# A change to a kernel

A Trainium2 kernel in Tile for eight cores. Each change is traced through the code before it is run; then its result is given, and at the end why.

## The inputs

From the reference program:

~~~python
D_MODEL = 1024
BATCH = 1
SEQ = 512
DEPTH = 2
N_META = 16
N_A = DEPTH // 2
N_B = DEPTH - N_A
N_HEADS = 8
HEAD_DIM = D_MODEL // N_HEADS
D_FF = 2816
CONV_WIDTH = 3
BLOCK = 128
PAD = (-N_META) % BLOCK
LN_EPS = 1e-5
DEEPNORM_ALPHA = (2 * DEPTH) ** 0.25
DEEPNORM_BETA = (8 * DEPTH) ** -0.25
NEG_INF = -1e30
kernel_name = "yoco_shortconv_fox_macaron_deepnorm"
_drawn_inputs = setup_float32
def setup_float32(seed: int = 0) -> dict:
    key = jax.random.key(0)
    ks = jax.random.split(key, 20)
    f32 = jnp.float32
    def nrm(k, shape, scale):
        return jax.random.normal(k, shape, f32) * scale
    d_s = D_MODEL ** -0.5
    f_s = D_FF ** -0.5
    x = nrm(ks[0], (BATCH, SEQ, D_MODEL), 1.0)
    meta = nrm(ks[1], (N_META, D_MODEL), 1.0)
    ffn1_wg = nrm(ks[2], (DEPTH, D_MODEL, D_FF), d_s)
    ffn1_wu = nrm(ks[3], (DEPTH, D_MODEL, D_FF), d_s)
    ffn1_wd = nrm(ks[4], (DEPTH, D_FF, D_MODEL), f_s * DEEPNORM_BETA)
    ffn2_wg = nrm(ks[5], (DEPTH, D_MODEL, D_FF), d_s)
    ffn2_wu = nrm(ks[6], (DEPTH, D_MODEL, D_FF), d_s)
    ffn2_wd = nrm(ks[7], (DEPTH, D_FF, D_MODEL), f_s * DEEPNORM_BETA)
    ln_gain = 1.0 + nrm(ks[8], (DEPTH, 3, D_MODEL), 0.02)
    ln_bias = nrm(ks[9], (DEPTH, 3, D_MODEL), 0.02)
    conv_w_in = nrm(ks[10], (N_A, D_MODEL, 3 * D_MODEL), d_s)
    conv_w = nrm(ks[11], (N_A, CONV_WIDTH, D_MODEL), CONV_WIDTH ** -0.5)
    conv_w_out = nrm(ks[12], (N_A, D_MODEL, D_MODEL), d_s * DEEPNORM_BETA)
    w_k = nrm(ks[13], (D_MODEL, D_MODEL), d_s)
    w_v = nrm(ks[14], (D_MODEL, D_MODEL), d_s * DEEPNORM_BETA)
    w_f = nrm(ks[15], (D_MODEL, N_HEADS), d_s * 0.5)
    kv_w = jnp.concatenate([w_k, w_v, w_f], axis=1)
    f_bias = 3.0 + nrm(ks[16], (N_HEADS,), 0.5)
    attn_w_q = nrm(ks[17], (N_B, D_MODEL, D_MODEL), d_s)
    attn_w_o = nrm(ks[18], (N_B, D_MODEL, D_MODEL), d_s * DEEPNORM_BETA)
    return {"x": x, "meta": meta,
            "ffn1_wg": ffn1_wg, "ffn1_wu": ffn1_wu, "ffn1_wd": ffn1_wd,
            "ffn2_wg": ffn2_wg, "ffn2_wu": ffn2_wu, "ffn2_wd": ffn2_wd,
            "ln_gain": ln_gain, "ln_bias": ln_bias,
            "conv_w_in": conv_w_in, "conv_w": conv_w, "conv_w_out": conv_w_out,
            "kv_w": kv_w, "f_bias": f_bias,
            "attn_w_q": attn_w_q, "attn_w_o": attn_w_o}
def setup_float32(seed=0):
    import zlib
    import numpy as np
    out = dict(_drawn_inputs(seed))
    spreads = {}
    factors = {'meta': 10.935, 'f_bias': 26.624, 'attn_w_q': 2.986}
    for name, (base, spread) in spreads.items():
        noise = np.random.default_rng([zlib.crc32(name.encode()), seed]).standard_normal(out[name].shape)
        drawn = base * np.exp(spread * noise) if base else spread * noise
        out[name] = __import__('jax').numpy.asarray(drawn.astype(out[name].dtype))
    for name, factor in factors.items():
        out[name] = (out[name] * factor).astype(out[name].dtype)
    return out
def setup_inputs():
    return {k: jnp.asarray(v).astype(jnp.bfloat16) for k, v in setup_float32(0).items()}
~~~

## The kernel

This version passes the check below.

~~~python
from concourse import mybir
import concourse.bass as bass
from concourse.masks import make_identity, make_causal_mask
CORES = ("core_a", "core_b", "hbm")
def input_shard_spec():
    return {
        "ffn1_wg": (None, None, CORES),
        "ffn1_wu": (None, None, CORES),
        "ffn1_wd": (None, CORES, None),
        "ffn2_wg": (None, None, CORES),
        "ffn2_wu": (None, None, CORES),
        "ffn2_wd": (None, CORES, None),
        "conv_w": (None, None, CORES),
        "conv_w_out": (None, CORES, None),
        "attn_w_q": (None, None, CORES),
        "attn_w_o": (None, CORES, None),
        "f_bias": (CORES,),
    }
GROUPS = [list(range(8))]
ALPHA = 4.0 ** 0.25
EPS = 1e-5
FT = ((0, 128), (128, 128), (256, 96))
SEED = -1.8343391965361263e-20
C3, CA, CB, CC = -0.31380043, 2.525840348338506, -1.675495131029699, 2.764005295886142
DG = ((0, 3), (3, 6), (6, 8))
NCH = 4
T0 = (0, 144, 272, 400)
NS = (144, 128, 128, 128)
NT0 = (18, 16, 16, 16)
KT = [(0, 16), (16, 144), (144, 272), (272, 400), (400, 528)]
BANKS = {"mm": 5, "ln": 2, "tr": 1}
LOAD_START = 15.0
LOAD_DUTY = 0.42
WARM = 0.7
NSEMS = 88
def RS(li, c):
    return False
def PR(li, c):
    return -(li * 4 + c)
class Plan:
    COLL = (0.65, 0.35)
    def __init__(self):
        self.ops = []
        self.last_w = {}
        self.readers = {}
        self.cur = 0
    def bank(self, kind):
        return {"kind": kind, "ops": [], "tile": None}
    def op(self, eng, dur, fn, r=(), w=(), b=(), prio=None, table=None, release=0.0, kind=None):
        i = len(self.ops)
        deps = set()
        for k in r:
            deps |= self.last_w.get(k, set())
            self.readers.setdefault(k, set()).add(i)
        for k in w:
            deps |= self.last_w.get(k, set()) | self.readers.get(k, set())
            self.last_w[k] = {i}
            self.readers[k] = set()
        deps.discard(i)
        for x in b:
            x["ops"].append(i)
        engs = (eng,) if isinstance(eng, str) else eng
        self.ops.append(dict(i=i, engs=engs, dur=dur, fn=fn, deps=deps, b=b, prio=self.cur if prio is None else prio, table=table, release=release, kind=kind, w=list(w)))
        return i
    @staticmethod
    def lat(a, e, b):
        if a["kind"] == "coll":
            return Plan.COLL[1]
        if a["kind"] == "rs":
            return 2.3
        if a["kind"] == "load":
            return 1.0
        if b["kind"] == "rs":
            return 0.25
        pre = Plan.COLL[0] if b["kind"] == "coll" else 0.15
        if e == "PE":
            return 0.0 if "PE" in b["engs"] else 0.2
        return pre
    def schedule(self):
        ops = self.ops
        n = len(ops)
        succ = [[] for _ in range(n)]
        for o in ops:
            for d in o["deps"]:
                succ[d].append(o["i"])
        tail = [0.0] * n
        for o in reversed(ops):
            i = o["i"]
            tail[i] = o["dur"] + max([Plan.lat(o, o["engs"][0], ops[s]) + tail[s] for s in succ[i]], default=0.0)
        pending = [len(o["deps"]) for o in ops]
        ready = [o["release"] for o in ops]
        free = {"PE": 0.0, "DVE": 0.0, "ACT": 0.0, "POOL": 0.0, "DMA": 0.0, "NET": 0.0}
        table = None
        slots = {k: [0.0] * c for k, c in BANKS.items()}
        left = {}
        cand = set(o["i"] for o in ops if not o["deps"])
        end = [0.0] * n
        start = [0.0] * n
        placed = [None] * n
        def alloc_at(o):
            t = 0.0
            for x in o["b"]:
                if "slot" not in x:
                    f = [s for s in slots[x["kind"]] if s is not None]
                    if not f:
                        return None
                    t = max(t, min(f))
            return t
        done = 0
        while done < n:
            opts = []
            for i in cand:
                o = ops[i]
                a = alloc_at(o)
                if a is None:
                    continue
                for e in o["engs"]:
                    t = max(ready[i], free[e], a)
                    opts.append((t, e, i))
            assert opts, "no operation can run"
            t0 = min(t for t, _, _ in opts)
            best = min((x for x in opts if x[0] <= t0 + 1e-9), key=lambda x: (-ops[x[2]]["prio"], -tail[x[2]], x[2]))
            t, e, i = best
            o = ops[i]
            cand.discard(i)
            dur = o["dur"]
            if e == "ACT" and o["table"] is not None and table not in o["table"]:
                table = o["table"][0]
                dur += 1.3
            for x in o["b"]:
                if "slot" not in x:
                    s = min((s for s in range(len(slots[x["kind"]])) if slots[x["kind"]][s] is not None), key=lambda s: slots[x["kind"]][s])
                    x["slot"] = s
                    slots[x["kind"]][s] = None
                    x["left"] = len(x["ops"])
                    x["end"] = 0.0
            start[i], end[i], placed[i] = t, t + dur, e
            free[e] = t + dur
            for x in o["b"]:
                x["left"] -= 1
                x["end"] = max(x["end"], t + dur + 0.2)
                if x["left"] == 0:
                    slots[x["kind"]][x["slot"]] = x["end"]
            for s in succ[i]:
                pending[s] -= 1
                ready[s] = max(ready[s], end[i] + Plan.lat(o, e, ops[s]))
                if pending[s] == 0:
                    cand.add(s)
            done += 1
        self.start, self.end, self.placed = start, end, placed
        return sorted(range(n), key=lambda i: (start[i], i))
def kernel(tc, ins, outs):
    nc = tc.nc
    bf = mybir.dt.bfloat16
    f32 = mybir.dt.float32
    i32 = mybir.dt.int32
    A = mybir.ActivationFunctionType
    Op = mybir.AluOpType
    X = mybir.AxisListType.X
    V = nc.vector
    S = nc.scalar
    G = nc.gpsimd
    out = outs[0]
    class PE:
        last = None
        def matmul(self, *a, **k):
            self.last = nc.tensor.matmul(*a, **k)
        def transpose(self, *a, **k):
            self.last = nc.tensor.transpose(*a, **k)
    T = PE()
    SYNC = mybir.DependencyInfo(mybir.DependencyClass.Sync, mybir.DependencyReason.DATA)
    RSQ = (
        (3, 2, SEED, 2, Op.mult, Op.mult, ("r",), "r2"),
        (4, 3, SEED, 1, Op.mult, Op.mult, ("r2", "v"), "w"),
        (6, 4, CB, 4, Op.add, Op.mult, ("w",), "q"),
        (7, 4, -CA, 2, Op.add, Op.mult, ("w", "r"), "f"),
        (5, 6, CC, 7, Op.add, Op.mult, ("q", "f"), "rs"),
    )
    P = Plan()
    op = P.op
    def mmt(n, cols):
        return n * max(0.027, cols * 0.000514)
    def vt_(cols, rate=0.96):
        return 0.065 + cols / rate / 1000
    with (
        tc.tile_pool(name="w", bufs=1) as wp,
        tc.tile_pool(name="act", bufs=1) as ap,
        tc.tile_pool(name="ps", bufs=1, space=bass.MemoryType.PSUM) as pp,
    ):
        made = {}
        def at(shape, dt, name):
            if name not in made:
                made[name] = ap.tile(shape, dt, name=name)
            return made[name]
        banks = {k: [pp.tile([128, 8, 128], bf, name=f"tr{i}") if k == "tr" else pp.tile([128, 512], f32, name=f"{k}{i}") for i in range(c)]
                 for k, c in BANKS.items()}
        def B(x):
            return banks[x["kind"]][x["slot"]]
        pid = nc.sync.partition_id()
        pidg = nc.gpsimd.partition_id()
        def evac(dst, src, eng):
            if eng == "ACT":
                S.copy(dst, src)
            else:
                V.tensor_copy(dst, src)
        EV = ("ACT", "DVE")
        load_clock = [0.0]
        def load(key, us, dst, src, late=True):
            rel = 1.2
            if late:
                rel = LOAD_START + load_clock[0] / LOAD_DUTY
                load_clock[0] += us
            i = op("DMA", us, lambda e: nc.sync.dma_start(out=dst(), in_=src()), w=[key], kind="load", release=rel)
            P.ops[i]["prio"] = -100 - i / 1000
            P.ops[i]["late"] = late
        xs = wp.tile([128, 4, 1024], bf, name="xs")
        xm = wp.tile([16, 1024], bf, name="xm")
        lnp_raw = wp.tile([48, 2, 128], bf, name="lnp_raw")
        cw_raw = wp.tile([128, 3], bf, name="cw_raw")
        fb_raw = wp.tile([128, 1], bf, name="fb_raw")
        W = {}
        def load_w(name, l, cols, late=True, key=None):
            t = wp.tile([128, 8, cols], bf, name=f"{name}_{l}")
            src = lambda: ins[name][l].rearrange("(k p) f -> p k f", p=128)
            n = 2 if cols > 128 else 1
            for a in range(n):
                ks = slice(a * 8 // n, (a + 1) * 8 // n)
                load((name, l, a), cols * 8 / 1310 / n, lambda ks=ks: t[:, ks], lambda ks=ks: src()[:, ks], late)
            return t, [(name, l, a) for a in range(n)]
        def load_wd(name, l, late=True):
            t = wp.tile([128, 3, 1024], bf, name=f"{name}_{l}")
            load((name, l, 0), 1.58, lambda: t[:, 0:2], lambda: ins[name][l, 0:256].rearrange("(k p) d -> p k d", p=128), late)
            load((name, l, 1), 0.6, lambda: t[0:96, 2], lambda: ins[name][l, 256:352], late)
            return t, [(name, l, 0), (name, l, 1)]
        def load_cols(name, src, offs, tot):
            t = wp.tile([128, 8, tot], bf, name=name)
            b = 0
            for i, (o, n) in enumerate(offs):
                load((name, i), 1.46 if n > 1 else 0.45, lambda b=b, n=n: t[:, :, b:b + n],
                     lambda o=o, n=n: src.rearrange("(k p) c -> p k c", p=128)[:, :, bass.ds(pid * n + o, n)])
                b += n
            return t, [(name, i) for i in range(len(offs))]
        def load_row(name):
            t = wp.tile([128, 1024], bf, name="r_" + name)
            load((name, 0), 0.8, lambda: t[:], lambda: ins[name][0])
            return t, [(name, 0)]
        def xload(c):
            load(("xs", c), 0.78, lambda: xs[:, c], lambda: ins["x"][0, c * 128:(c + 1) * 128], False)
        load(("xm",), 0.09, lambda: xm[:], lambda: ins["meta"][:, :], False)
        xload(0)
        W["g", 0, 1] = load_w("ffn1_wg", 0, 352, False)
        xload(1)
        W["u", 0, 1] = load_w("ffn1_wu", 0, 352, False)
        load(("lnp0",), 0.07, lambda: lnp_raw[:, 0], lambda: ins["ln_gain"][:, :, :].rearrange("l s (k p) -> (l s k) p", p=128), False)
        load(("lnp1",), 0.07, lambda: lnp_raw[:, 1], lambda: ins["ln_bias"][:, :, :].rearrange("l s (k p) -> (l s k) p", p=128), False)
        xload(2)
        W["d", 0, 1] = load_wd("ffn1_wd", 0, False)
        xload(3)
        load(("cw_raw",), 0.17, lambda: cw_raw[:], lambda: ins["conv_w"][0].rearrange("j c -> c j"), False)
        load(("fb_raw",), 0.06, lambda: fb_raw[:], lambda: ins["f_bias"][None, :].to_broadcast([128, 1]), False)
        wcin, wcin_k = load_cols("wcin", ins["conv_w_in"][0], ((1024, 128), (2048, 128), (0, 128)), 384)
        wcout, wcout_k = load_row("conv_w_out")
        for s in ("g", "u"):
            W[s, 0, 2] = load_w("ffn2_w" + s, 0, 352)
        W["d", 0, 2] = load_wd("ffn2_wd", 0)
        wkv, wkv_k = load_cols("wkv", ins["kv_w"], ((0, 128), (1024, 128), (2048, 1)), 257)
        for s in ("g", "u"):
            W[s, 1, 1] = load_w("ffn1_w" + s, 1, 352)
        W["d", 1, 1] = load_wd("ffn1_wd", 1)
        wq, wq_k = load_w("attn_w_q", 0, 128)
        wo, wo_k = load_row("attn_w_o")
        for s in ("g", "u"):
            W[s, 1, 2] = load_w("ffn2_w" + s, 1, 352)
        W["d", 1, 2] = load_wd("ffn2_wd", 1)
        ident = wp.tile([128, 128], bf, name="ident")
        make_identity(nc, ident[:])
        onesd = wp.tile([128, 128], bf, name="onesd")
        V.memset(onesd[:], 1.0 / 1024)
        gexp = wp.tile([128, 2, 48, 18], bf, name="gexp")
        cdiag = wp.tile([128, 3, 128], bf, name="cdiag")
        cmask = wp.tile([128, 128], bf, name="cmask")
        utri = wp.tile([128, 128], f32, name="utri")
        onesf = wp.tile([128, 128], f32, name="onesf")
        ones3 = wp.tile([3, 128], bf, name="ones3")
        fg = wp.tile([128, 6, 5], f32, name="fg")
        pre = wp.tile([128, 6], f32, name="pre")
        fc = wp.tile([128, 5, 3], bf, name="fc")
        fb = wp.tile([128, 1], f32, name="fb")
        ubuf = wp.tile([128, 2 + 528], bf, name="ubuf")
        lng = wp.tile([128, 2, 48], bf, name="lng")
        cw = wp.tile([128, 3], f32, name="cw")
        s5 = wp.tile([1, 1], bf, name="s5")
        kT = wp.tile([128, 528], bf, name="kT")
        vt = wp.tile([128, 5, 128], bf, name="vt")
        ct = wp.tile([3, 528], bf, name="ct")
        op("ACT", 0.06, lambda e: S.activation(s5[0:1, 0:1], ident[0:1, 0:1], A.Silu), w=["s5"], table=("silu",))
        wb = P.bank("mm")
        for _ in range(7):
            op("PE", 0.43, lambda e: [T.matmul(B(wb)[:, 0:128], lhsT=onesd[:], rhs=onesd[:], start=True, stop=True) for _ in range(4)], b=[wb], release=0.8)
        def setup():
            x = P.bank("tr")
            def tr(e):
                for j in range(2):
                    T.transpose(B(x)[:, j, 0:48], lnp_raw[:, j], ident[0:48, 0:48])
            op("PE", 0.15, tr, r=[("lnp0",), ("lnp1",)], w=["lngp"], b=[x])
            op("DVE", 0.2, lambda e: V.tensor_copy(lng[:], B(x)[:, 0:2, 0:48]), r=["lngp"], w=["lng"], b=[x])
            for li in range(6):
                for j in range(2):
                    op("POOL", 0.35, lambda e, j=j, li=li: G.tensor_copy(
                        gexp[:, j, li * 8:(li + 1) * 8], lng[:, j, li * 8:(li + 1) * 8].unsqueeze(2).to_broadcast([128, 8, 18])),
                        r=["lng"], w=[("gexp", j, li)])
                if li == 0:
                    op("POOL", 0.2, lambda e: G.tensor_copy(cw[:], cw_raw[:]), r=[("cw_raw",)], w=["cw"])
                    def cd(e):
                        G.memset(ubuf[:, 0:2], 0.0)
                        for j in range(3):
                            G.tensor_scalar(out=cdiag[:, j], in0=ident[:], scalar1=cw[:, j:j + 1], scalar2=None, op0=Op.mult)
                    op("POOL", 1.0, cd, r=["cw"], w=["cdiag"])
            def rest(e):
                make_causal_mask(nc, cmask[:], -1e30)
                G.memset(onesf[:], 1.0)
                G.memset(utri[:], 1.0)
                G.affine_select(out=utri[:], in_=utri[:], compare_op=Op.is_ge, fill=0.0, base=0, pattern=[[1, 128]], channel_multiplier=-1)
                G.memset(ones3[:], 1.0)
                G.memset(fg[:, 0], 1e30)
                G.memset(pre[:, 0:1], 0.0)
                G.tensor_copy(fb[:], fb_raw[:])
            op("POOL", 4.0, rest, r=[("fb_raw",)], w=["consts"])
        def transpose_in(c, dst, parts):
            for src, key, lo, n in parts:
                x = P.bank("tr")
                def tr(e, src=src, n=n, x=x):
                    for k in range(8):
                        T.transpose(B(x)[:, k, 0:n], src[:, k * 128:(k + 1) * 128], ident[0:n, 0:n])
                op("PE", 0.53 if n > 16 else 0.22, tr, r=[key], w=[("trx", c, lo)], b=[x])
                for a in (0, 4):
                    op(EV, vt_(4 * n), lambda e, a=a, lo=lo, n=n, x=x: evac(dst[:, a:a + 4, lo:lo + n], B(x)[:, a:a + 4, 0:n], e),
                       r=[("trx", c, lo)], w=[("h", c, a, lo)], b=[x])
        class Rows:
            def __init__(self, tile, flat, keys, lo=0):
                self.tile, self.flat, self.lo, self.keys = tile, flat, lo, keys
            def rhs(self, k):
                return self.tile[:, k, self.lo:] if self.flat else self.tile[:, :, k, :]
        def mm8(x, lo, n, lhs, h, rows=128):
            def f(e):
                for k in range(8):
                    T.matmul(B(x)[0:rows, lo:lo + n], lhsT=lhs(k), rhs=h.rhs(k), start=(k == 0), stop=(k == 7))
            return f
        def down(c, li, wfn, wk, rhs, rk, ks, N, nt):
            part = at([128, 64 * NT0[c]], bf, f"part{c}")[:, 0:64 * nt].rearrange("p (s k t) -> p s k t", s=8, k=8)
            for gi, (d0, d1) in enumerate(DG):
                x = P.bank("mm")
                def mm(e, d0=d0, d1=d1, x=x):
                    for d in range(d0, d1):
                        for i, (k, kn) in enumerate(ks):
                            T.matmul(B(x)[:, (d - d0) * N:(d - d0 + 1) * N], lhsT=wfn(k, kn, d), rhs=rhs[0:kn, k], start=(i == 0), stop=(i == len(ks) - 1))
                op("PE", mmt((d1 - d0) * len(ks), N), mm, r=wk + rk, w=[("dn", c, gi)], b=[x])
                op(EV, vt_((d1 - d0) * N), lambda e, d0=d0, d1=d1, x=x: evac(
                    part[:, :, d0:d1].rearrange("p s d t -> p d s t"),
                    B(x)[:, 0:(d1 - d0) * N].rearrange("p (d s t) -> p d s t", s=8, t=nt), e),
                    r=[("dn", c, gi)], w=[("part", c, gi)], b=[x])
            return part
        def ffn(c, li, l, s, h, N, nt):
            P.cur = PR(li, c)
            (wg, wgk), (wu, wuk), (wd, wdk) = W["g", l, s], W["u", l, s], W["d", l, s]
            act = at([128, 3, N], bf, f"act{c}_{N}")
            sg = at([128, 3, N], bf, f"sg{c}_{N}")
            th = at([128, 3, N], f32, f"th{c % 2}") if l == 1 else None
            for w, wk, nm in ((wg, wgk, "g"), (wu, wuk, "u")):
                x = P.bank("mm")
                for i, (f0, fn) in enumerate(FT):
                    op("PE", mmt(8, N), mm8(x, i * N, N, lambda k, w=w, f0=f0, fn=fn: w[:, k, f0:f0 + fn], h, fn),
                       r=wk + h.keys, w=[("p" + nm, c, i)], b=[x])
                for pi, (p, a, b) in enumerate(((128, 0, 2), (96, 2, 3))):
                    cols = (b - a) * N
                    pk = [("p" + nm, c, i) for i in range(a, b)]
                    src = lambda x=x, p=p, a=a, b=b: B(x)[0:p, a * N:b * N]
                    fl = lambda t, p=p, a=a, b=b: t[0:p, a:b].rearrange("p a n -> p (a n)")
                    if nm == "u":
                        op("DVE", vt_(cols), lambda e, src=src, fl=fl: V.scalar_tensor_tensor(
                            out=fl(act), in0=fl(sg), scalar=0.5 if l == 0 else 0.25, in1=src(), op0=Op.mult, op1=Op.mult),
                            r=pk + [("sg", c, pi)], w=[("act", c, pi)], b=[x])
                    elif l == 0:
                        op("ACT", 0.06 + cols / 1200, lambda e, src=src, fl=fl: S.activation(fl(sg), src(), A.Silu),
                           r=pk, w=[("sg", c, pi)], b=[x], table=("silu",))
                    else:
                        op("ACT", 0.06 + cols / 1200, lambda e, src=src, fl=fl: S.activation(fl(th), src(), A.Tanh, scale=0.5),
                           r=pk, w=[("th", c % 2, pi)], b=[x], table=("silu", "exp"))
                        op("DVE", vt_(cols), lambda e, src=src, fl=fl: V.scalar_tensor_tensor(
                            out=fl(sg), in0=fl(th), scalar=1.0, in1=src(), op0=Op.add, op1=Op.mult),
                            r=pk + [("th", c % 2, pi)], w=[("sg", c, pi)], b=[x])
            return down(c, li, lambda k, kn, d: wd[0:kn, k, d * 128:(d + 1) * 128], wdk, act, [("act", c, 0), ("act", c, 1)],
                        [(i, fn) for i, (_, fn) in enumerate(FT)], N, nt)
        def exchange(c, nt, dst, src, r, w, tile, part=None, **pat):
            sem = sems.pop()
            rs = "reduce" in pat
            def go(e):
                inc = cc.remote_dma_broadcast_einops(dst(), src(), remote_sem=sem, **pat)
                cc.wait_inc(sem, inc, acquire=[tile[:]], acquire_for_writing=[part] if rs else [])
            if not rs:
                op("DMA", 0.82 if nt == 18 else 0.73, go, r=r, w=w, kind="coll")
                return
            told = sems.pop()
            word = FLAGS[c]
            def tell(e):
                inc = cc.remote_dma_broadcast_einops(word[:, :, :], part[:, 0, 0, 0:1], remote_sem=told, repeat="R p f -> S p R f")
                cc.wait_inc(told, inc, acquire=[word[:], part])
            op("DMA", 0.05, tell, r=r, w=[("word", c)], kind="coll")
            op("NET", 0.05, go, r=r + [("word", c)], w=w + r, kind="rs")
        def reduce_ln(c, li, part, nt, hres, hk, final=False):
            n = 8 * nt
            yy = at([128, 8, 2, nt], bf, f"yy{c}_{nt}")
            y = yy[:, :, 0]
            x = P.bank("ln")
            pk = [("part", c, g) for g in range(3)]
            if RS(li, c):
                recv = RSUM[c]
                exchange(c, nt, lambda: recv[:, 0:n], lambda: part.rearrange("p s k t -> p (s k t)"), pk, [("rsum", c)], recv, part,
                         reduce="R p (S f) -> S p f", op=Op.add)
                op("DVE", vt_(n), lambda e: V.scalar_tensor_tensor(
                    out=y, in0=hres, scalar=ALPHA, in1=recv[:, 0:n].rearrange("p (k t) -> p k t", k=8), op0=Op.mult, op1=Op.add),
                   r=[("rsum", c), hk], w=[("y", c)])
            else:
                recv = RECV[c]
                exchange(c, nt, lambda: recv[:, :, 0:n], lambda: part.rearrange("p s k t -> p s (k t)"), pk, [("recv", c)], recv,
                         rearrange="R p S f -> S p R f")
                def sm8(e):
                    for r in range(8):
                        T.matmul(B(x)[:, 0:n], lhsT=ident[:], rhs=recv[:, r, 0:n], start=(r == 0), stop=(r == 7))
                op("PE", mmt(8, n), sm8, r=[("recv", c)], w=[("sum", c)], b=[x])
                op("DVE", vt_(n), lambda e: V.scalar_tensor_tensor(
                    out=y, in0=hres, scalar=ALPHA, in1=B(x)[:, 0:n].rearrange("p (k t) -> p k t", k=8), op0=Op.mult, op1=Op.add),
                   r=[("sum", c), hk], w=[("y", c)], b=[x])
            def sq(e):
                if e == "ACT":
                    S.activation(yy[:, :, 1], y, A.Square)
                else:
                    V.tensor_tensor(out=yy[:, :, 1], in0=y, in1=y, op=Op.mult)
            op(("DVE", "ACT"), vt_(n, 1.9), sq, r=[("y", c)], w=[("y2", c)])
            st = lambda a, b: B(x)[:, 160 + a * nt:160 + b * nt]
            def stats(e):
                for k in range(8):
                    T.matmul(st(0, 2), lhsT=onesd[:], rhs=yy[:, k].rearrange("p a t -> p (a t)"), start=(k == 0), stop=(k == 7))
            op("PE", mmt(8, 2 * nt), stats, r=[("y", c), ("y2", c)], w=[("st", c)], b=[x])
            sm = at([128, 8, nt], f32, f"sm{c}_{nt}")
            bc = lambda a: a.unsqueeze(1).to_broadcast([128, 8, nt])
            z = at([128, 2, 8, nt], bf, f"z{c}_{nt}")
            gk = lambda j: gexp[:, j, li * 8:(li + 1) * 8, 0:nt]
            K = lambda *a: [("lnk", c) + (i,) for i in a]
            op("ACT", 0.07, lambda e: S.activation(sm[:, 0], st(0, 1), A.Square), r=[("st", c)], w=K("m2"), b=[x])
            op("DVE", 0.09, lambda e: V.scalar_tensor_tensor(out=sm[:, 1], in0=st(1, 2), scalar=EPS, in1=sm[:, 0], op0=Op.add, op1=Op.subtract),
               r=[("st", c)] + K("m2"), w=K("v"), b=[x])
            op("DVE", vt_(n), lambda e: V.tensor_tensor(out=z[:, 0], in0=y, in1=bc(st(0, 1)), op=Op.subtract), r=[("st", c), ("y", c)], w=K("z0"), b=[x])
            op("DVE", 0.085, lambda e: V.tensor_scalar(out=sm[:, 2].bitcast(i32), in0=sm[:, 1].bitcast(i32), scalar1=1, scalar2=-1,
                                                      op0=Op.logical_shift_right, op1=Op.bitwise_xor), r=K("v"), w=K("r"))
            op("DVE", vt_(n, 1.9), lambda e: V.tensor_tensor(out=z[:, 1], in0=z[:, 0], in1=gk(0), op=Op.mult), r=K("z0") + [("gexp", 0, li)], w=K("z1"))
            for o_, a, sc, b, p0, p1, rr, ww in RSQ:
                op("DVE", 0.09, lambda e, o_=o_, a=a, sc=sc, b=b, p0=p0, p1=p1: V.scalar_tensor_tensor(
                    out=sm[:, o_], in0=sm[:, a], scalar=sc, in1=sm[:, b], op0=p0, op1=p1), r=K(*rr), w=K(ww))
            zr = at([128, 8, nt], bf, f"zr{c}_{nt}")
            op("DVE", vt_(n), lambda e: V.scalar_tensor_tensor(out=zr[:], in0=bc(sm[:, 5]), scalar=SEED * C3, in1=z[:, 1], op0=Op.mult, op1=Op.mult),
               r=K("rs", "z1"), w=K("zr"))
            if not final:
                hs = at([128, 8, nt], bf, f"hs{c}_{li % 2}_{nt}")
                op("DVE", vt_(n, 1.9), lambda e: V.tensor_tensor(out=hs[:], in0=zr[:], in1=gk(1), op=Op.add),
                   r=K("zr") + [("gexp", 1, li)], w=[("hs", c, li % 2)])
                return hs
            o = at([128, nt, 4, 2], bf, f"of{c}")
            op("DVE", vt_(n), lambda e: V.tensor_tensor(out=o[:].rearrange("p t k j -> p (k j) t"), in0=zr[:], in1=gk(1), op=Op.add),
               r=K("zr") + [("gexp", 1, li)], w=[("o", c)])
            return o
        def gather(c, li, hs, nt, flat=False):
            if flat:
                hT = HFLAT[c]
                dst, pat = hT[:].rearrange("p k (r t) -> p k r t", r=8), "R p k t -> S p k R t"
                key = ("hF", c)
            else:
                hT = HT[c, li % 2]
                dst, pat = hT[:, :, :, 0:nt], "R p k t -> S p R k t"
                key = ("hT", c, li % 2)
            exchange(c, nt, lambda: dst, lambda: hs[:], [("hs", c, li % 2)], [key], hT, repeat=pat)
            return Rows(hT if flat or nt == NT0[c] else hT[:, :, :, 0:nt], flat, [key])
        def conv(c, li, h, N, nt):
            P.cur = PR(li, c)
            t0 = T0[c]
            sb = at([128, 2, N], bf, f"cv{c}")
            xs_ = [P.bank("mm") for _ in range(3)]
            for j in range(3):
                op("PE", mmt(8, N), mm8(xs_[j], 0, N, lambda k, j=j: wcin[:, k, j * 128:(j + 1) * 128], h), r=[wcin_k[j]] + h.keys, w=[("cp", c, j)], b=[xs_[j]])
                if j == 1:
                    op("DVE", vt_(N), lambda e: V.tensor_tensor(out=ubuf[:, 2 + t0:2 + t0 + N], in0=sb[:, 0], in1=B(xs_[1])[:, 0:N], op=Op.mult),
                       r=[("cs", c, 0), ("cp", c, 1)], w=[("ub", c)], b=[xs_[1]])
                else:
                    op(EV, vt_(N), lambda e, j=j: evac(sb[:, j // 2], B(xs_[j])[:, 0:N], e), r=[("cp", c, j)], w=[("cs", c, j // 2)], b=[xs_[j]])
            x = P.bank("mm")
            def taps(e):
                for j in range(3):
                    T.matmul(B(x)[:, 0:N], lhsT=cdiag[:, j], rhs=ubuf[:, t0 + j:t0 + j + N], start=(j == 0), stop=(j == 2))
            op("PE", mmt(3, N), taps, r=["cdiag", ("ub", c)] + ([("ub", c - 1)] if c else []), w=[("cy", c)], b=[x])
            zc = at([128, 1, N], bf, f"zc{c}")
            op("DVE", vt_(N), lambda e: V.tensor_tensor(out=zc[:, 0], in0=sb[:, 1], in1=B(x)[:, 0:N], op=Op.mult), r=[("cs", c, 1), ("cy", c)], w=[("zc", c)], b=[x])
            return down(c, li, lambda k, kn, d: wcout[:, d * 128:(d + 1) * 128], wcout_k, zc, [("zc", c)], [(0, 128)], N, nt)
        def kv(c, h, N):
            P.cur = PR(2.6, c)
            x = P.bank("mm")
            op("PE", mmt(8, N), mm8(x, 0, N, lambda k: wkv[:, k, 0:128], h), r=[wkv_k[0]] + h.keys, w=[("pk", c)], b=[x])
            op(EV, vt_(N), lambda e: evac(kT[:, T0[c]:T0[c] + N], B(x)[:, 0:N], e), r=[("pk", c)], w=[("kT", c)], b=[x])
            tiles = [(0, 0, 16), (1, 16, 144)] if c == 0 else [(c + 1, 0, 128)]
            for j, a, b in tiles:
                y = P.bank("mm")
                def mm(e, a=a, b=b, y=y):
                    for k in range(8):
                        T.matmul(B(y)[0:b - a, 0:129], lhsT=h.tile[:, k, a:b], rhs=wkv[:, k, 128:257], start=(k == 0), stop=(k == 7))
                op("PE", mmt(8, 129), mm, r=wkv_k[1:] + h.keys, w=[("pv", j)], b=[y])
                op("DVE", 0.07, lambda e, a=a, b=b, j=j, y=y: V.tensor_scalar(
                    out=fg[0:b - a, 0, j:j + 1], in0=B(y)[0:b - a, 128:129], scalar1=fb[0:b - a, 0:1], scalar2=None, op0=Op.add),
                   r=[("pv", j), "consts"], w=[("fcol", j)], b=[y])
                op(EV, vt_(128), lambda e, a=a, b=b, j=j, y=y: evac(vt[0:b - a, j], B(y)[0:b - a, 0:128], e), r=[("pv", j)], w=[("vt", j)], b=[y])
        def forget(j0, j1):
            n = j1 - j0
            t = fg[:, :, j0:j1]
            x, y = P.bank("mm"), P.bank("tr")
            F = lambda *a: [("f", i, j0) for i in a]
            op("DVE", 0.08, lambda e: V.scalar_tensor_tensor(out=t[:, 1], in0=t[:, 0], scalar=-1.0, in1=t[:, 0], op0=Op.mult, op1=Op.max),
               r=[("fcol", j) for j in range(j0, j1)], w=F(1))
            op("ACT", 0.1, lambda e: S.activation(t[:, 2], t[:, 1], A.Exp, scale=-1.0), r=F(1), w=F(2), table=("exp",))
            def y0(e):
                V.tensor_scalar(out=t[:, 3], in0=t[:, 2], scalar1=-0.306852819, scalar2=1.0, op0=Op.mult, op1=Op.add)
                V.tensor_tensor(out=t[:, 3], in0=t[:, 3], in1=t[:, 2], op=Op.mult)
            op("DVE", 0.3, y0, r=F(2), w=F(3))
            op("ACT", 0.1, lambda e: S.activation(t[:, 1], t[:, 3], A.Exp), r=F(3), w=F(1, 8), table=("exp",))
            def halley(e):
                V.scalar_tensor_tensor(out=t[:, 4], in0=t[:, 2], scalar=1.0, in1=t[:, 1], op0=Op.add, op1=Op.subtract)
                V.scalar_tensor_tensor(out=t[:, 5], in0=t[:, 2], scalar=1.0, in1=t[:, 1], op0=Op.add, op1=Op.add)
                V.reciprocal(t[:, 5], t[:, 5])
                V.scalar_tensor_tensor(out=t[:, 3], in0=t[:, 0], scalar=0.0, in1=t[:, 3], op0=Op.min, op1=Op.subtract)
                V.scalar_tensor_tensor(out=t[:, 4], in0=t[:, 4], scalar=-2.0, in1=t[:, 5], op0=Op.mult, op1=Op.mult)
                V.tensor_tensor(out=t[:, 4], in0=t[:, 4], in1=t[:, 3], op=Op.add)
            op("DVE", 1.1, halley, r=F(2, 3, 8), w=F(4))
            op("DVE", 0.08, lambda e: V.tensor_tensor_scan(out=pre[:, j0 + 1:j1 + 1], data0=onesf[:, 0:n], data1=t[:, 4], initial=pre[:, j0:j0 + 1], op0=Op.mult, op1=Op.add),
               r=F(4) + ["consts", ("pre", j0)], w=[("pre", j1)])
            def cum(e):
                T.matmul(B(x)[:, j0:j1], lhsT=utri[:], rhs=t[:, 4], start=True, stop=False)
                T.matmul(B(x)[:, j0:j1], lhsT=onesf[:], rhs=pre[:, j0:j1], start=False, stop=True)
            op("PE", 0.5, cum, r=["consts", ("pre", j1)] + F(4), w=F(5), b=[x])
            def chain(e):
                ps = B(x)[:, j0:j1]
                V.tensor_scalar(out=fc[:, j0:j1, 0], in0=ps, scalar1=-1.0, scalar2=None, op0=Op.mult)
                V.scalar_tensor_tensor(out=t[:, 5], in0=ps, scalar=-1.0, in1=fc[:, j0:j1, 0], op0=Op.mult, op1=Op.subtract)
                V.tensor_copy(fc[:, j0:j1, 1], t[:, 5])
                V.tensor_tensor(out=fc[:, j0:j1, 2], in0=t[:, 5], in1=fc[:, j0:j1, 1], op=Op.subtract)
            op("DVE", 0.8, chain, r=F(5), w=F(6), b=[x])
            def tr(e):
                for j in range(j0, j1):
                    T.transpose(B(y)[0:3, j - j0], fc[:, j], ident[:])
            op("PE", 0.07 * n, tr, r=F(6), w=F(7), b=[y])
            def out_(e):
                a = j0
                if j0 == 0:
                    V.tensor_copy(ct[:, 0:16], B(y)[0:3, 0, 0:16])
                    a = 1
                V.tensor_copy(ct[:, KT[a][0]:KT[j1 - 1][1]].rearrange("p (j t) -> p j t", t=128), B(y)[0:3, a - j0:n])
            op("DVE", vt_(128 * n) + (0.08 if j0 == 0 else 0), out_, r=F(7), w=[("ct", j) for j in range(j0, j1)], b=[y])
        def attn(c, li, h, nt):
            P.cur = PR(li, c)
            N = 128
            x = P.bank("mm")
            op("PE", mmt(8, N), mm8(x, 0, N, lambda k: wq[:, k], h), r=wq_k + h.keys, w=[("pq", c)], b=[x])
            qT = at([128, N], bf, f"qT{c}")
            op("ACT", 0.17, lambda e: S.mul(qT[:], B(x)[:, 0:N], 128.0 ** -0.5), r=[("pq", c)], w=[("qT", c)], b=[x])
            nj = c + 2
            nk = KT[nj - 1][1]
            groups = [list(range(nj))] if c < 3 else [[0, 1, 2], [3, 4]]
            sm = at([128, 8], f32, f"am{c}")
            p = at([128, 528], bf, f"p{c}")
            scs = []
            for gi, js in enumerate(groups):
                sc = P.bank("mm")
                lo, hi = KT[js[0]][0], KT[js[-1]][1]
                def score(e, sc=sc, lo=lo, hi=hi, js=js):
                    T.matmul(B(sc)[:, 0:hi - lo], lhsT=qT[:], rhs=kT[:, lo:hi], start=True, stop=False, skip_group_check=True)
                    T.matmul(B(sc)[:, 0:hi - lo], lhsT=ones3[:], rhs=ct[:, lo:hi], start=False, stop=js[-1] != nj - 1, skip_group_check=True)
                    if js[-1] == nj - 1:
                        T.matmul(B(sc)[:, hi - lo - 128:hi - lo], lhsT=ident[:], rhs=cmask[:], start=False, stop=True, skip_group_check=True)
                op("PE", mmt(1, 2 * (hi - lo)) + 0.27, score, r=[("qT", c), "consts"] + [("ct", j) for j in js] + [("kT", max(0, j - 1)) for j in js], w=[("sc", c, gi)], b=[sc])
                op("DVE", vt_(hi - lo), lambda e, sc=sc, lo=lo, hi=hi, gi=gi: V.tensor_reduce(
                    out=sm[:, gi:gi + 1], in_=B(sc)[:, 0:hi - lo], axis=X, op=Op.max, negate=True), r=[("sc", c, gi)], w=[("mx", c, gi)], b=[sc])
                scs.append((sc, lo, hi))
            two = len(groups) == 2
            mk = [("mx", c, 0)]
            if two:
                op("DVE", 0.07, lambda e: V.tensor_tensor(out=sm[:, 2:3], in0=sm[:, 0:1], in1=sm[:, 1:2], op=Op.min), r=[("mx", c, 0), ("mx", c, 1)], w=[("mx", c, 2)])
                mk = [("mx", c, 2)]
            nmax = sm[:, 2:3] if two else sm[:, 0:1]
            for gi, (sc, lo, hi) in enumerate(scs):
                op("ACT", 0.1 + (hi - lo) / 1200, lambda e, sc=sc, lo=lo, hi=hi, gi=gi: S.activation(
                    p[:, lo:hi], B(sc)[:, 0:hi - lo], A.Exp, bias=nmax, accum_out=sm[:, 3 + gi:4 + gi]), r=mk + [("sc", c, gi)], w=[("p", c, gi)], b=[sc], table=("exp",))
            pk = [("p", c, gi) for gi in range(len(groups))]
            def norm(e):
                if two:
                    V.tensor_tensor(out=sm[:, 5:6], in0=sm[:, 3:4], in1=sm[:, 4:5], op=Op.add)
                V.reciprocal(sm[:, 6:7], sm[:, 5:6] if two else sm[:, 3:4])
                V.tensor_scalar(out=p[:, 0:nk], in0=p[:, 0:nk], scalar1=sm[:, 6:7], scalar2=None, op0=Op.mult)
            op("DVE", 0.75 if two else 0.5, norm, r=pk, w=[("pn", c)])
            t = P.bank("tr")
            pT = at([128, 5, 128], bf, f"pT{c}")
            def tr(e):
                for j in range(nj):
                    a, b = KT[j]
                    T.transpose(B(t)[0:b - a, j], p[:, a:b], ident[:])
            op("PE", mmt(nj, 128) + 0.2, tr, r=[("pn", c)], w=[("pt", c)], b=[t])
            op("ACT", 0.17, lambda e: S.copy(pT[0:16, 0], B(t)[0:16, 0]), r=[("pt", c)], w=[("pT", c, 0)], b=[t])
            op("DVE", vt_(128 * (nj - 1)), lambda e: V.tensor_copy(pT[:, 1:nj], B(t)[:, 1:nj]), r=[("pt", c)], w=[("pT", c, 1)], b=[t])
            po = P.bank("mm")
            def pv(e):
                for j in range(nj):
                    kn = KT[j][1] - KT[j][0]
                    T.matmul(B(po)[:, 0:128], lhsT=vt[0:kn, j], rhs=pT[0:kn, j], start=(j == 0), stop=(j == nj - 1))
            op("PE", mmt(nj, 128) + 0.2, pv, r=[("pT", c, 0), ("pT", c, 1)] + [("vt", j) for j in range(nj)], w=[("po", c)], b=[po])
            oT = at([128, 1, N], bf, f"oT{c}")
            op(EV, vt_(128), lambda e: evac(oT[:, 0], B(po)[:, 0:128], e), r=[("po", c)], w=[("oT", c)], b=[po])
            return down(c, li, lambda k, kn, d: wo[:, d * 128:(d + 1) * 128], wo_k, oT, [("oT", c)], [(0, 128)], N, nt)
        def emit(c, o):
            t = P.bank("tr")
            def tr(e):
                for j in range(2):
                    T.transpose(B(t)[0:64, j], o[:, :, :, j].rearrange("p t k -> p (t k)"), ident[:])
            op("PE", 0.13, tr, r=[("o", c)], w=[("ot", c)], b=[t])
            osb = at([64, 2, 128], bf, f"osb{c}")
            op(EV, vt_(256), lambda e: evac(osb[:], B(t)[0:64, 0:2], e), r=[("ot", c)], w=[("osb", c)], b=[t])
            od = OD[c]
            odv = od[0:64].rearrange("p k n -> p (k n)")[:, 0:2048].rearrange("p (r f) -> p r f", r=8)
            exchange(c, 16, lambda: odv, lambda: osb[:].rearrange("p j f -> p (j f)"), [("osb", c)], [("od", c)], od, repeat="R p f -> S p R f")
            outs_.append(lambda e: nc.sync.dma_start(
                out=out[0, c * 128:(c + 1) * 128].rearrange("(r t) (k f) -> (t k) r f", r=8, k=4), in_=odv))
        CS = range(NCH)
        RECV = [wp.tile([128, 8, 8 * NT0[c]], bf, name=f"recv{c}") for c in CS]
        HT = {(c, j): wp.tile([128, 8, 8, NT0[c]], bf, name=f"hT{c}_{j}") for c in CS for j in range(2)}
        HFLAT = [wp.tile([128, 8, NS[c]], bf, name=f"hF{c}") for c in CS]
        OD = [W["g", 0, 1][0], W["u", 0, 1][0], W["g", 0, 2][0], W["u", 0, 2][0]]
        RSUM = [wp.tile([128, 8 * NT0[c]], bf, name=f"rsum{c}") for c in CS]
        outs_ = []
        h = [None] * NCH
        hs = [None] * NCH
        FLAGS = [wp.tile([128, 8, 1], bf, name=f"word{c}") for c in CS]
        shared = [t[:] for t in OD + RECV + RSUM + FLAGS + list(HT.values()) + HFLAT]
        parts_ = [at([128, 64 * NT0[c]], bf, f"part{c}")[:] for c in CS]
        with tc.collective(replica_groups=GROUPS, shared_outs=shared, shared_ins=parts_, sems=NSEMS) as cc:
            sems = list(cc.sems)
            setup()
            for c in CS:
                P.cur = PR(0, c)
                t = HFLAT[c]
                lo = NS[c] - 128
                parts = [(xs[:, c], ("xs", c), lo, 128)]
                if c == 0:
                    parts.insert(0, (xm[:], ("xm",), 0, 16))
                transpose_in(c, t, parts)
                keys = [("h", c, a, p[2]) for p in parts for a in (0, 4)]
                h[c] = Rows(t, True, keys)
                nt = NT0[c]
                r0 = at([128, 8, nt], bf, f"hs{c}_1_{nt}")
                op("POOL", 0.4, lambda e, t=t, r0=r0, nt=nt: G.tensor_copy(r0[:], t[:, :, bass.ds(pidg * nt, nt)]), r=keys, w=[("hs", c, 1)])
                part = ffn(c, 0, 0, 1, h[c], NS[c], nt)
                hs[c] = reduce_ln(c, 0, part, nt, r0[:], ("hs", c, 1))
                h[c] = gather(c, 0, hs[c], nt)
            for c in CS:
                part = conv(c, 1, h[c], NS[c], NT0[c])
                hs[c] = reduce_ln(c, 1, part, NT0[c], hs[c][:], ("hs", c, 0))
                h[c] = gather(c, 1, hs[c], NT0[c])
            for c in CS:
                part = ffn(c, 2, 0, 2, h[c], NS[c], NT0[c])
                hs[c] = reduce_ln(c, 2, part, NT0[c], hs[c][:], ("hs", c, 1))
                h[c] = gather(c, 2, hs[c], NT0[c], flat=True)
            for c in CS:
                kv(c, h[c], NS[c])
                if c == 0:
                    r0 = at([128, 8, 16], bf, "hs0_2_16")
                    op("POOL", 0.4, lambda e, r0=r0: G.tensor_copy(r0[:], HFLAT[0][:, :, bass.ds(pidg * 16 + 16, 16)]), r=[("hF", 0)], w=[("hs", 0, 2)])
                    hres, hk = r0, ("hs", 0, 2)
                else:
                    hres, hk = hs[c], ("hs", c, 0)
                if c == 1:
                    forget(0, 3)
                elif c == 3:
                    forget(3, 5)
                hx = Rows(h[c].tile, True, h[c].keys, 16 if c == 0 else 0)
                part = ffn(c, 3, 1, 1, hx, 128, 16)
                hs[c] = reduce_ln(c, 3, part, 16, hres[:], hk)
                h[c] = gather(c, 3, hs[c], 16)
            for c in CS:
                part = attn(c, 4, h[c], 16)
                hs[c] = reduce_ln(c, 4, part, 16, hs[c][:], ("hs", c, 1))
                h[c] = gather(c, 4, hs[c], 16)
            for c in CS:
                part = ffn(c, 5, 1, 2, h[c], 128, 16)
                o = reduce_ln(c, 5, part, 16, hs[c][:], ("hs", c, 0), final=True)
                emit(c, o)
            for c, f in enumerate(outs_):
                i = op("DMA", 0.8, f, r=[("od", c)] + ([("sum", 3)] if c < 3 else []), kind="out")
                P.ops[i]["late"] = c < 3
            order = P.schedule()
            posts = sorted((max(0.0, P.start[i] - 1.4) if P.ops[i].get("late") and P.ops[i]["kind"] == "load" else P.start[i], i) for i in order)
            pe = [i for i in order if P.placed[i] == "PE"]
            fill = {}
            for a, b in zip(pe, pe[1:]):
                gap = P.start[b] - P.end[a]
                if gap > 0.2 and P.ops[a]["prio"] > PR(5, 3) - 0.5 and P.start[a] > 8:
                    fill[a] = min(int((gap - 0.1) * WARM / 0.066), 40)
            ET = mybir.EngineType
            with tc.manual_schedule(engines={ET.PE, ET.DVE, ET.Activation, ET.SP}):
                for _, i in posts:
                    o = P.ops[i]
                    r = o["fn"](P.placed[i])
                    for _ in range(fill.get(i, 0)):
                        T.matmul(banks["ln"][0][:, 256:384], lhsT=ident[:], rhs=ident[:], start=True, stop=True, skip_group_check=True)
                    if o.get("late") and T.last is not None:
                        tc.add_manual_dep(r.ins, T.last.ins.name, SYNC, reason="weights stay out of the way of exchanges")
~~~

## The check

Each version is built for the chip and then run in the instruction-level simulator with its race detector on. The run must end, and the outputs must be finite and agree with the reference within bounds. A version can fail by a data race, a semaphore race, a deadlock, NaN or inf, wrong values, a read of memory that it has not written, or a refusal by the build. The simulator fills memory that was never written with NaN and refuses most reads of bytes that still belong to an earlier tile. Tile gives a tile its slot at its first write; tiles of one tag take their slots in the order in which the code first writes them, while other ready work may be reordered; a deadlock over slots is found when the kernel is built.

## Change 1, to the kernel above

~~~diff
--- before.py
+++ after.py
@@ -34,7 +34,7 @@
 WARM = 0.7
 NSEMS = 88
 def RS(li, c):
-    return False
+    return li in (0, 2, 3, 5) and (li, c) != (5, 3)
 def PR(li, c):
     return -(li * 4 + c)
 class Plan:
@@ -403,7 +403,7 @@
             told = sems.pop()
             word = FLAGS[c]
             def tell(e):
-                inc = cc.remote_dma_broadcast_einops(word[:, :, :], part[:, 0, 0, 0:1], remote_sem=told, repeat="R p f -> S p R f")
+                inc = cc.remote_dma_broadcast_einops(word[:], part[0:16, 0, :, 0], remote_sem=told, repeat="R p f -> S p R f")
                 cc.wait_inc(told, inc, acquire=[word[:], part])
             op("DMA", 0.05, tell, r=r, w=[("word", c)], kind="coll")
             op("NET", 0.05, go, r=r + [("word", c)], w=w + r, kind="rs")
@@ -642,7 +642,7 @@
         outs_ = []
         h = [None] * NCH
         hs = [None] * NCH
-        FLAGS = [wp.tile([128, 8, 1], bf, name=f"word{c}") for c in CS]
+        FLAGS = [wp.tile([16, 8, 8], bf, name=f"word{c}") for c in CS]
         shared = [t[:] for t in OD + RECV + RSUM + FLAGS + list(HT.values()) + HFLAT]
         parts_ = [at([128, 64 * NT0[c]], bf, f"part{c}")[:] for c in CS]
         with tc.collective(replica_groups=GROUPS, shared_outs=shared, shared_ins=parts_, sems=NSEMS) as cc:
~~~

### Trace

1. Hunks. `RS` now returns true for li 0, 2, 3, 5 except (5, 3): 15 of 24 reductions move from RECV plus the PE sum to `RSUM` and a reducing exchange, each popping two semaphores. `tell` now sends `part[0:16, 0, :, 0]` into the whole `word[:]`. FLAGS tiles go from [128, 8, 1] to [16, 8, 8] bf16.

2. Are there enough semaphores? Reductions use 9·1 + 15·2 = 39, gathers for li 0 to 4 use 20, emits use 4. The total is 63 against `NSEMS = 88`. Each exchange pops its own, so no count is shared; every core runs the same plan and pops in the same order.

3. Shapes of `tell`. Source is p=16, f=8 (stride nt); pattern "R p f -> S p R f" gives 16 x 8 x 8, matching `word`. The strided last dim makes two-byte descriptors, 16·8·8 = 1024 per core. Slow, but the Trainium skill gives it as a cost; nothing printed refuses it.

4. Shapes of `go`. Source "p (S f)" is 64·nt columns: 1152 for nt=18, 1024 for nt=16. Destination `recv[:, 0:n]` is 144 or 128. Chunk 0 from li=3 uses n=128 inside a 144-column tile, read back over the same 128. `RSUM` and `parts_` are both in the shared lists.

5. Can a peer fetch from or combine a `part` that is not complete? Three evacuations write `part[:, :, d0:d1]` for k 0..2, 3..5, 6..7. The new source runs over all k for s=0, so it touches bytes of each evacuation and the data dependence waits for all three; a k=0 source would have touched only the first. Each evacuation covers all s and partitions in one instruction, so 16 partitions suffice. `cc.wait_inc(told, inc, acquire=[word[:], part])` then covers `part`, which `go` reads, so `go` follows the words.

6. Can `part` be overwritten while a peer still uses it? Chunk c, li=0: the next writer is conv's `down` at li=1, whose matmuls need gather (c, 0). That gather holds every peer's `hs`, made after that peer's `rsum` arrived. The middle trip, li=2 to 3, goes through the flat gather likewise; li=3 to 4 through HT. `acquire_for_writing=[part]` and the plan keys `w=w + r` add the local order.

7. Is `RSUM[c]` overwritten before its reader finishes? The DVE op that writes `y` reads it at li=0; the next reduction at li=2 needs this core's new word, which follows its new part, hence its gathers and that `y`. For li 2, 3, 5 the same chain holds. Chunk 0 at li=3 takes `hres` from a Pool copy, yet `y` still reads `rsum`.

8. Other shared buffers. RECV now serves li 1, 4 and (5, 3); a peer's li=4 send comes after gathers holding this core's li=1 sum, and (5, 3) comes after gather (3, 4). HT and HFLAT rewrites need peers to hold sums containing this core's part, which follows the matmuls reading the old tile. `word` is read by no compute; its rewrites are separated by whole layers.

9. PSUM. On the new branch bank `x` is first used by `stats` at columns 160 to 196, with start at k=0; no sum columns are read. Warm-up matmuls into `ln` 0 at 256:384 sit between operations, and each accumulation group is inside one operation, so no open group loses its bits.

10. Plan and deadlock. Kinds "coll" and "rs" have latencies in `lat`, and "NET" is in `free`. `tell` precedes `go` through ("word", c) in an identical order on all cores, so no core posts a `go` ahead of its own word. The output gate `("sum", 3)` is still produced at li=5 because (5, 3) is exempt.

11. Space and values. FLAGS grow from 16 to 128 bytes of data per partition, 448 in total, and `RSUM` already existed. The eight-way sum moves from fp32 PSUM to a bf16 result of a reducing DMA; `y` is rounded to bf16 straight after, so added error is of that size. How the reduction rounds internally is not printed.

12. Weighing: no printed line gives a race, hang or unwritten read. The riskiest new access is the reduction over peers' `part`, closed by the all-k word source and the `told` acquire. The remaining risk is the unseen reduce helper. The forecast is a pass.

Verdict before the run: it passes the check (chance of passing: 66 in 100).

### Result

The version passed the check.

## Why change 1 passed

A near version failed with a data race:

~~~text
concourse.bass_interp.WorkerRaceCondition: Worker process crashed during simulation: 1 (exit code 1), 2 (exit code 1), 3 (exit code 1), 4 (exit code 1), 5 (exit code 1), 6 (exit code 1), 7 (exit code 1), 8 (exit code 1)
Worker 1 raised bass_rust.RaceCondition: Multi-core race on part0_185: prior op issued by core 0, current op issued by core 4 (detected on core 0)
READ(part0_185) without proper synchronization with prior op WRITE(part0_185) which is core 0 Activation instruction #10, but this READ is only synchronized with core 0 Activation instructions through #9.
[cut]
~~~

From that version to this one:

~~~diff
--- before.py
+++ after.py
@@ -404,5 +404,5 @@
             word = FLAGS[c]
             def tell(e):
-                inc = cc.remote_dma_broadcast_einops(word[:, :, :], part[:, 0, 0, 0:1], remote_sem=told, repeat="R p f -> S p R f")
+                inc = cc.remote_dma_broadcast_einops(word[:], part[0:16, 0, :, 0], remote_sem=told, repeat="R p f -> S p R f")
                 cc.wait_inc(told, inc, acquire=[word[:], part])
             op("DMA", 0.05, tell, r=r, w=[("word", c)], kind="coll")
@@ -643,5 +643,5 @@
         h = [None] * NCH
         hs = [None] * NCH
-        FLAGS = [wp.tile([128, 8, 1], bf, name=f"word{c}") for c in CS]
+        FLAGS = [wp.tile([16, 8, 8], bf, name=f"word{c}") for c in CS]
         shared = [t[:] for t in OD + RECV + RSUM + FLAGS + list(HT.values()) + HFLAT]
         parts_ = [at([128, 64 * NT0[c]], bf, f"part{c}")[:] for c in CS]
~~~

The weakest place is the reducing exchange. `reduce=` is a read: each receiver pulls its slice out of all eight cores' `part`, so a peer's write must be finished before another core's pull. The only cross-core notice is `word`, sent by `tell`, and `acquire=[word[:], part]` makes the puller's later accesses wait for it.

The notice proves only what its sender had waited for, and its own source read is what makes the sender wait for the evacuations of `part`. `down` fills `part` with three evacuations, k 0..2, 3..5 and 6..7, on ACT or DVE as planned. The listing `r=r` on the plan's `op` fixes the order in which the code writes the operations, not completion.

The near version sent `part[:, 0, 0, 0:1]`, which is k=0 and therefore only the first evacuation. Its run shows core 4 reading `part0_185` unsynchronised with core 0's Activation #10, synchronised only through #9. That write is likely the second or third evacuation; the message does not say which.

`part[0:16, 0, :, 0]` takes every k, so it depends on all three. Each evacuation is one instruction over 128 partitions and all s, so 16 partitions suffice. `word` became [16, 8, 8] to fit that source. In the kernel before change 1, `RS` returned False and `tell` never ran. The rule comes from the code and the tools' settled behaviour, not a skill page.

On a chip. No chip run of this version is shown, and a pass in the simulator leaves that open.

The trace in hindsight. Step 5 decided it: it saw that a k=0 source "would have touched only the first" evacuation, which is the near version's race, and that the all-k source waits for all three. The recount agrees: 15 reducing exchanges, 9·1 + 15·2 + 20 + 4 = 63 semaphores of 88, 1024 elements per `tell`, and 4·112 = 448 bytes of data more for `word`. Step 6 rests on the gathers and adds `acquire_for_writing=[part]`, which holds this core's rewrites until the peers' reads are counted. Step 11 left the reduction's rounding open, as an unprinted matter; the pass settles it for the simulator's bounds only. Steps 7 to 10 found no fault, and the pass agrees.

To carry over. When a small message announces that a buffer is ready for peers to pull, check that its source bytes overlap every instruction that wrote that buffer, or that the sender is otherwise ordered after those writes, because the message's own read waits only for the writes it overlaps.
